# A change to a kernel

A Trainium2 kernel in Tile. Each change is traced through the code before it is run; then its result is given, and at the end why.

## The inputs

From the reference program:

~~~python
D_MODEL = 1024
BATCH = 1
SEQ = 1024
DEPTH = 1
MEM_LEN = 256
N_MLSTM_HEADS = 4
MLSTM_HEAD_DIM = 128
MLSTM_WIDTH = N_MLSTM_HEADS * MLSTM_HEAD_DIM
CONV_WIDTH = 4
MLSTM_CHUNK = 128
N_DIFF_HEADS = 4
DIFF_QK_DIM = 64
DIFF_V_DIM = 2 * DIFF_QK_DIM
DIFF_WIDTH = N_DIFF_HEADS * DIFF_V_DIM
Q_BLOCK = 128
N_MEM_HEADS = 4
MEM_HEAD_DIM = 128
MEM_WIDTH = N_MEM_HEADS * MEM_HEAD_DIM
MIX_WIDTH = MLSTM_WIDTH + DIFF_WIDTH + MEM_WIDTH
IN_WIDTHS = (MLSTM_WIDTH, MLSTM_WIDTH, MLSTM_WIDTH,
             2 * N_DIFF_HEADS * DIFF_QK_DIM, 2 * N_DIFF_HEADS * DIFF_QK_DIM, DIFF_WIDTH, DIFF_WIDTH,
             MEM_WIDTH, MEM_WIDTH)
IN_WIDTH = 4608
NORM_EPS = 1e-6
_first_inputs = first_inputs
_narrow_inputs = first_inputs
DEPTH_2 = 2
N_MIXERS = 2
SSM_GROUP = 16
SSM_GROUPS = D_MODEL // SSM_GROUP
SSM_STATE = 64
CONV_WIDTH_2 = 3
FFN_HIDDEN = ((8 * D_MODEL + 3 * 256 - 1) // (3 * 256)) * 256
N_SSM_LAYERS = (DEPTH_2 + 1) // 2
N_CONV_LAYERS = DEPTH_2 // 2
def setup_inputs(seed=0):
    out = dict(first_inputs(seed))
    for name, value in second_inputs(seed + 1).items():
        if name != "x":
            out[name + "_2"] = value
    return out
def setup_inputs(seed=0):
    import zlib
    import numpy as np
    out = dict(_drawn_inputs(seed))
    spreads = {}
    factors = {'norm1_g_2': 8.0,
     'norm2_g_2': 8.0,
     'b_ada_2': 8.0,
     'ssm_a_re_2': 64.0,
     'ssm_a_im_2': 64.0,
     'ssm_log_step_2': 64.0,
     'ssm_b_re_2': 64.0,
     'ssm_b_im_2': 64.0,
     'ssm_c_re_2': 64.0,
     'ssm_c_im_2': 64.0,
     'ssm_d_2': 8.0,
     'ssm_w_out_2': 8.0,
     'conv_w_in_2': 3.141,
     'conv_w_2': 3.107,
     'conv_w_out_2': 3.113,
     'w_ffn_in_2': 4.044,
     'w_ffn_out_2': 4.039,
     'final_g_2': 7.932}
    for name, (base, spread) in spreads.items():
        noise = np.random.default_rng([zlib.crc32(name.encode()), seed]).standard_normal(out[name].shape)
        drawn = base * np.exp(spread * noise) if base else spread * noise
        out[name] = __import__('jax').numpy.asarray(drawn.astype(out[name].dtype))
    for name, factor in factors.items():
        out[name] = (out[name] * factor).astype(out[name].dtype)
    return out
~~~

## The kernel

This version passes the check below. Parts that the changes do not touch are left out, as marked.

~~~python
import math
from contextlib import ExitStack
import numpy as np
import concourse.bass as bass
import concourse.tile as tile
from concourse import mybir
F32 = mybir.dt.float32
F32R = mybir.dt.float32r
I32 = mybir.dt.int32
AF = mybir.ActivationFunctionType
ALU = mybir.AluOpType
AX = mybir.AxisListType
P = 128
T = 1024
HT = 512
NB = 8
EPS = 1e-6
NEG = -1.0e30
NF = 22
LAG, PRE, HB, TAIL, STEP = 2, 2, 5, 6, 2
COLS = {"mem_norm_g": 8, "norm_g": 8, "conv_w": 16, "conv_b": 4, "mnorm_g": 4, "skip_m": 4,
        "dnorm_g": 4, "final_g": 8, "final_g_2": 8, "c": 8, "norm1_g": 16, "norm2_g": 16, "conv_w2": 24}
FGROUPS = [(0, 5), (5, 10), (10, 14), (14, 18), (18, 22)]
class Env:
    def __init__(self, ctx, tc, d, out):
        self.ctx, self.tc, self.nc, self.d, self.out = ctx, tc, tc.nc, d, out
        nc = self.nc
        self.const = ctx.enter_context(tc.tile_pool(name="const", bufs=1))
        self.wp = None
        self.ps = None
        self.np_ = ctx.enter_context(tc.tile_pool(name="np", bufs=1))
        self.bg, self.pin = [], False
        self.dr = ctx.enter_context(
            tc.tile_pool(name="dr", bufs=1, space=bass.MemoryType.DRAM))
        c = self.const
        self.ident = c.tile([P, P], F32, name="ident")
        self.ones = c.tile([P, P], F32, name="ones")
        nc.vector.memset(self.ones, 1.0)
        self.ones_r = c.tile([P, P], F32R, name="ones_r")
        nc.scalar.activation(self.ones_r, self.ones, AF.Copy)
        self.ident_r = c.tile([P, P], F32R, name="ident_r")
        self.cols = c.tile([P, sum(COLS.values())], F32, name="cols")
        self.mag8 = c.tile([P, 32], F32, name="mag8")
        self.mhalf = c.tile([P, 8], F32, name="mhalf")
        nc.vector.memset(self.mhalf, -0.5)
    def first(self):
        self.nc.sync.dma_start(out=self.cols, in_=self.d["cols"])
        self.nc.sync.dma_start(out=self.ident, in_=self.d["c_ident"])
        self.nc.scalar.activation(self.ident_r, self.ident, AF.Copy)
    def t2(self, name, dt=F32, w=HT):
        return self.np_.tile([P, w], dt, tag="t2", name=name, bufs=6)
    def tick(self):
        while self.bg:
            try:
                next(self.bg[0])
                return
            except StopIteration:
                self.bg.pop(0)
    def drain(self):
        while self.bg:
            self.tick()
    def psum(self, bufs):
        if self.ps is not None:
            self.ps.release()
        self.ps = None
        if bufs:
            self.ps = self.tc.alloc_tile_pool(name="ps", bufs=1, space=bass.MemoryType.PSUM,
                                              reuse_waits="tile")
            self.psb = bufs
    def mm(self, tag="mm", name="mm", shape=(P, HT)):
        return self.ps.tile(list(shape), F32, tag=tag, name=name, bufs=self.psb[tag])
    def act(self, *a, **k):
        i = self.nc.scalar.activation(*a, **k)
        if self.pin:
            self.tc.keep_in_program_order(i)
        return i
    def split(self, hi, lo, src):
        nc = self.nc
        self.act(hi, src, AF.Copy)
        nc.vector.tensor_tensor(out=lo, in0=src, in1=hi.bitcast(F32), op=ALU.subtract)
    def mm3(self, out, lhs, rhs, first, last):
        nc = self.nc
        (lh, ll), (rh, rl) = lhs, rhs
        nc.tensor.matmul(out, lh, rh, start=first, stop=False)
        nc.tensor.matmul(out, lh, rl, start=False, stop=False)
        nc.tensor.matmul(out, ll, rh, start=False, stop=last)
    def wraw(self, src, shape):
        raw = self.wp.tile([P] + list(shape), F32, tag="raw", name="wraw", bufs=self.rbufs)
        self.nc.sync.dma_start(out=raw, in_=src)
        return raw
    def wsplit(self, raw, shape):
        hi = self.wp.tile([P] + list(shape), F32R, tag="wh", name="wh", bufs=self.wbufs)
        lo = self.wp.tile([P] + list(shape), F32R, tag="wl", name="wl", bufs=self.wbufs)
        self.split(hi, lo, raw)
        return hi, lo
    def wload(self, src, shape):
        return self.wsplit(self.wraw(src, shape), shape)
    def plan(self, items):
        self.todo, self.ready = list(items), []
    def wnext(self, ahead=1, take=True):
        while self.todo and len(self.ready) <= ahead:
            self.ready.append(self.wload(*self.todo.pop(0)))
        return self.ready.pop(0) if take else None
    def weights(self, n, raw=3):
        self.wbufs, self.rbufs = n, raw
        self.wp = self.tc.alloc_tile_pool(name="wp", bufs=1, reuse_waits="tile")
    def col(self, key):
        o = 0
        for k, n in COLS.items():
            if k == key:
                return self.cols[:, o:o + n]
            o += n
    def colsum(self, accs, name, tag="aux", n=4):
        pc = self.mm(tag, name)
        for j in range(n):
            for i, acc in enumerate(accs):
                self.nc.tensor.matmul(pc[:, j:j + 1], acc[:, j * P:(j + 1) * P],
                                      self.ones[:, 0:1], start=(i == 0), stop=(i == len(accs) - 1))
        return pc
    def rstd(self, pc, pool, n, name):
        nc = self.nc
        v = pool.tile([P, 4], F32, tag="var", name=name + "v", bufs=4)
        nc.vector.tensor_scalar(out=v, in0=pc[:, 0:4], scalar1=1.0 / n, scalar2=EPS,
                                op0=ALU.mult, op1=ALU.add)
        r = pool.tile([P, 4], F32, tag="rstd", name=name + "r", bufs=4)
        nc.gpsimd.tensor_tensor(out=r, in0=v, in1=self.mhalf[:, 0:4], op=ALU.pow)
        return r
    def spread32(self, r, pool, name, tag="aux"):
        nc = self.nc
        dg = pool.tile([P, HT], F32, tag="t2", name=name + "dg", bufs=6)
        nc.vector.tensor_tensor(out=dg.rearrange("p (a b) -> p a b", b=P),
                                in0=self.ident.unsqueeze(1).to_broadcast([P, 4, P]),
                                in1=r.unsqueeze(2).to_broadcast([P, 4, P]), op=ALU.mult)
        R = self.mm(tag, name + "R")
        nc.tensor.matmul(R, self.ones, dg, start=True, stop=True)
        return R
    def spread(self, r, pool, name, tag="aux", n=4):
        nc = self.nc
        dh = pool.tile([P, HT], F32R, tag="t2", name=name + "dh", bufs=6)
        dl = pool.tile([P, HT], F32R, tag="t2", name=name + "dl", bufs=6)
        w = n * P
        for j in range(n):
            s = slice(j * P, (j + 1) * P)
            nc.vector.tensor_scalar(out=dh[:, s], in0=self.ident, scalar1=r[:, j:j + 1],
                                    scalar2=None, op0=ALU.mult)
            nc.vector.scalar_tensor_tensor(out=dl[:, s], in0=self.ident, scalar=r[:, j:j + 1],
                                           in1=dh[:, s].bitcast(F32), op0=ALU.mult,
                                           op1=ALU.subtract)
        R = self.mm(tag, name + "R")
        nc.tensor.matmul(R[:, 0:w], self.ones_r, dh[:, 0:w], start=True, stop=False)
        nc.tensor.matmul(R[:, 0:w], self.ones_r, dl[:, 0:w], start=False, stop=True)
        return R
class SqSum:
    def __init__(self, e, pool, name):
        self.e, self.pool, self.name, self.acc, self.new = e, pool, name, None, None
    def add(self, src, scale=1.0):
        e = self.e
        w = src.shape[-1]
        q = self.pool.tile([P, w], F32, tag="t2", name=self.name + "sq", bufs=6)
        e.act(q, src, AF.Square, scale=scale)
        if self.new is not None:
            if self.acc is None:
                self.acc = self.new
            else:
                e.nc.vector.tensor_tensor(out=self.acc, in0=self.acc, in1=self.new, op=ALU.add)
        self.new = q
    def parts(self):
        return [t for t in (self.acc, self.new) if t is not None]
def half(h):
    return slice(h * HT, (h + 1) * HT)
def order(n, tail):
    o = [(m, h) for m in range(n - tail) for h in range(2)]
    o += [(m, 0) for m in range(n - tail, n)] + [(m, 1) for m in range(n - tail, n)]
    return o
def phase_projections(e):
    nc, tc, d = e.nc, e.tc, e.d
    hpool = tc.alloc_tile_pool(name="hT", bufs=1, side="right", reuse_waits="tile")
    sp = tc.alloc_tile_pool(name="p1", bufs=18, reuse_waits="tile")
    np_ = tc.alloc_tile_pool(name="p1n", bufs=1, reuse_waits="tile")
    e.weights(3)
    def slot(shape, dt=F32, name="s"):
        return sp.tile(list(shape), dt, tag="s", name=name)
    e.psum({"mm": 4, "aux": 4})
    e.first()
    mg, ng = e.col("mem_norm_g"), e.col("norm_g")
    mx = [slot([P, 4, 256], name=f"mx{i}") for i in range(2)]
    for i in range(2):
        nc.sync.dma_start(out=mx[i], in_=d["memT"][:, 4 * i:4 * i + 4])
        if i == 0:
            wmk = {0: e.wraw(d["w_mk"][0], (8, P))}
    xb = [slot([P, T], name=f"x{b}") for b in range(NB)]
    hT = [tuple(hpool.tile([P, T], F32R, name=f"h{p}{b}", tag=f"h{p}{b}") for p in range(2))
          for b in range(NB)]
    def load_half(h):
        for b in range(NB):
            nc.sync.dma_start(out=xb[b][:, half(h)], in_=d["xT"][b, :, half(h)])
    wmk[1] = e.wraw(d["w_mk"][1], (8, P))
    load_half(0)
    wmk[2] = e.wraw(d["w_mk"][2], (8, P))
    e.pin = True
    wmk[0] = e.wsplit(wmk[0], (8, P))
    mT = [[slot([P, 4, 256], F32R, name=f"mT{i}{p}") for p in range(2)] for i in range(2)]
    for b in range(NB):
        g, c = mg[:, b:b + 1], b % 4
        src, (hi, lo) = mx[b // 4][:, c], [t[:, c] for t in mT[b // 4]]
# ... lines 206 to 208 left out
    def squares(h):
        sq = SqSum(e, e.np_, f"n0{h}")
        for b in range(NB):
            sq.add(xb[b][:, half(h)])
        return sq
    def norm_half(h, sq):
        r = e.rstd(e.colsum(sq.parts(), "cs"), e.np_, 1024.0, "n0")
        yield
        R = e.spread32(r, e.np_, "n0")
        for b in range(NB):
            t = e.t2("hx")
            nc.vector.scalar_tensor_tensor(out=t, in0=xb[b][:, half(h)], scalar=ng[:, b:b + 1],
                                           in1=R, op0=ALU.mult, op1=ALU.mult)
            e.split(hT[b][0][:, half(h)], hT[b][1][:, half(h)], t)
            if b % 2:
                yield
    km = e.dr.tile([P, 4, 256], F32, name="kmem")
    vm = e.dr.tile([P, 2, HT], F32, name="vmem")
    def mem_norm():
        q = [slot([P, 4, 256], name=f"mq{i}") for i in range(2)]
        for i in range(2):
            e.act(q[i], mx[i], AF.Square)
        nc.vector.tensor_tensor(out=q[0], in0=q[0], in1=q[1], op=ALU.add)
        nc.vector.tensor_tensor(out=q[0][:, 0:2], in0=q[0][:, 0:2], in1=q[0][:, 2:4], op=ALU.add)
        pc = e.colsum([q[0][:, i] for i in range(2)], "csm", n=2)
        nc.vector.memset(pc[:, 2:4], 1.0)
        r = e.rstd(pc, e.np_, 1024.0, "nm")
        Rm = slot([P, 256], name="Rm")
        nc.scalar.activation(Rm, e.spread(r, e.np_, "nm", n=2)[:, 0:256], AF.Copy)
        return r, Rm
    def mem_k(h4):
        pt = e.mm("mm", "pkm")
        for j in range(2):
            w = wmk[h4 + j] if h4 + j in wmk else e.wraw(d["w_mk"][h4 + j], (8, P))
            if h4 + j:
                w = e.wsplit(w, (8, P))
            for k in range(NB):
                e.mm3(pt[:, j * 256:(j + 1) * 256], (w[0][:, k], w[1][:, k]),
                      (mT[k // 4][0][:, k % 4], mT[k // 4][1][:, k % 4]), k == 0, k == NB - 1)
        return pt
    def mem_k_store(h4, pt):
        t = e.t2("kmt").rearrange("p (a b) -> p a b", a=2)
        nc.vector.tensor_tensor(out=t, in0=pt.rearrange("p (a b) -> p a b", a=2),
                                in1=Rm.unsqueeze(1).to_broadcast([P, 2, 256]), op=ALU.mult)
        nc.scalar.dma_start(out=km[:, h4:h4 + 2], in_=t)
# ... lines 254 to 287 left out
    wq = np_.tile([P, 4, P], F32, name="wq")
    nc.sync.dma_start(out=wq, in_=d["wqkv"][:, 0:4])
    wks = np_.tile([P, 4, P], F32, name="wks")
    nc.sync.dma_start(out=wks, in_=d["wqkv"][:, 4:8])
    nc.vector.tensor_scalar(out=wks, in0=wks, scalar1=float(P) ** -0.5, scalar2=None, op0=ALU.mult)
    wv = np_.tile([P, 4, P], F32, name="wv")
# ... lines 294 to 297 left out
    bif = np_.tile([36, 1], F32, name="bif")
    nc.sync.dma_start(out=bif, in_=d["b_if"])
    G = slot([P, T], name="G")
# ... lines 301 to 305 left out
    bmask = np_.tile([36, 4, 8], F32, name="bmask")[32:36]
    nc.sync.dma_start(out=bmask, in_=d["c_bmask"])
    tri = np_.tile([P, P], F32, name="tri")
    nc.sync.dma_start(out=tri, in_=d["c_tri"])
    def gemm_half(pt, w, h):
        for k in range(NB):
            e.mm3(pt, (w[0][:, k], w[1][:, k]),
                  (hT[k][0][:, half(h)], hT[k][1][:, half(h)]), k == 0, k == NB - 1)
    def proj(m, name):
        w = e.wnext()
        for h in range(2):
            pt = e.mm("mm", name)
            gemm_half(pt, w, h)
            yield h, pt
            e.tick()
    def proj_store(m, dst, func, scale=1.0):
        for h, pt in proj(m, f"pj{m}"):
            t = e.t2("st")
            nc.scalar.activation(t, pt, func, scale=scale)
            nc.sync.dma_start(out=dst[:, half(h)], in_=t)
    def proj_qk(nm, m0, sc):
        qk[nm] = e.dr.tile([4, P, T], F32, name=nm)
        for h4 in range(4):
            proj_store(m0 + h4, qk[nm][h4], AF.Copy, sc)
    def proj_tok(evac):
        w0, w1 = e.wnext(2), e.wnext()
        for tb in range(0, NB, 2):
            pt = e.mm("mm", "ptok")
            for j in range(2):
                tok = slice((tb + j) * P, (tb + j + 1) * P)
                e.tick()
                for k in range(NB):
                    w = w0 if k < 4 else w1
                    e.mm3(pt[:, j * 256:(j + 1) * 256], (hT[k][0][:, tok], hT[k][1][:, tok]),
                          (w[0][:, k % 4], w[1][:, k % 4]), k == 0, k == NB - 1)
            evac(tb, pt)
# ... lines 342 to 346 left out
    z0 = e.dr.tile([4, P, T], F32, name="zm")
# ... lines 348 to 360 left out
    for br, m0 in (("m", 8), ("d", 24), ("c", 32)):
        zs[br] = z0 if br == "m" else e.dr.tile([4, P, T], F32, name="z" + br)
        for h4 in range(4):
            if br == "m" and h4 < 2:
                continue
            proj_store(m0 + h4, zs[br][h4], AF.Silu)
# ... lines 367 to 369 left out
    for h4 in range(4):
# ... lines 371 to 388 left out
    yml = e.dr.tile([4, P, T], F32, name="y_m")
    sig = {}
    def head_pair_o(pr):
        to = [slot([P, 4, 256], name=f"o{pr}{q}") for q in range(2)]
        def evac(tb, pt):
            v = to[tb // 4][:, tb % 4:tb % 4 + 2].rearrange("p a b -> p (a b)")
            nc.scalar.activation(v, pt, AF.Tanh, scale=0.5)
            nc.vector.tensor_scalar(out=v, in0=v, scalar1=0.5, scalar2=0.5, op0=ALU.mult, op1=ALU.add)
        proj_tok(evac)
        sig[pr] = to
# ... lines 399 to 402 left out
    weff = np_.tile([P, 8, 36], F32, name="weff")
    pw = e.mm("aux", "pweff")
    for h4 in range(4):
# ... lines 406 to 408 left out
    for h4 in range(4):
# ... lines 410 to 414 left out
        for h4 in range(4):
# ... lines 416 to 433 left out
    amax = np_.tile([4, 8], F32, name="amax")
    nc.vector.tensor_reduce(out=amax, in_=c3(a), axis=AX.X, op=ALU.max)
    mnew = np_.tile([4, 8], F32, name="mnew")
    bend = np_.tile([4, 8], F32, name="bend")
# ... lines 438 to 440 left out
    mprev = np_.tile([4, 8], F32, name="mprev")
# ... lines 442 to 453 left out
    dec4 = np_.tile([4, 4, 8], F32, name="dec4")
# ... lines 455 to 459 left out
    dec = np_.tile([P, 32], F32, name="dec")
    nc.scalar.activation(dec, pdc[:, 0:32], AF.Copy)
    cols = np_.tile([P, 8, 68], F32, name="cols")
# ... lines 463 to 469 left out
    qk["qd"] = e.dr.tile([4, P, T], F32, name="qd")
    def proj_qd(h4):
        proj_store(12 + h4, qk["qd"][h4], AF.Copy, 64 ** -0.5)
    proj_qd(0)
    def head(h4, prev):
# ... lines 475 to 480 left out
        S = slot([P, 8, P], name="S")
        C = slot([P, 8, 129], name="C")
# ... lines 483 to 551 left out
        sm = lambda n: np_.tile([P, 8], F32, tag="sm", name=n, bufs=6)
# ... lines 553 to 575 left out
        def late():
# ... lines 577 to 580 left out
            for h in range(2):
                pt = e.mm("aux", "pyt")
                for c in range(4):
                    cc = h * 4 + c
                    dg = np_.tile([P, P], F32, tag="dg", name="dg", bufs=2)
# ... lines 586 to 596 left out
    for h4 in range(4):
# ... lines 598 to 604 left out
    vd = e.dr.tile([P, 8, 4, P], F32, name="vd")
    for pr in range(2):
        def evac(tb, pt, pr=pr):
            t = e.t2("st")
            nc.scalar.activation(t, pt, AF.Copy)
            nc.scalar.dma_start(out=vd[:, tb:tb + 2, 2 * pr:2 * pr + 2],
                              in_=t.rearrange("p (a b c) -> p a b c", a=2, b=2))
# ... lines 612 to 618 left out
def out_part(e, src, g, h, x, pair, done=None):
    nc, d = e.nc, e.d
    ys = []
    for h4 in range(4):
        ys.append(pair(src[h4][:, half(h)]))
        if h4 % 2:
            yield
    for m in range(NB):
        w = e.wload(d["w_out"][m, :, 4 * g:4 * g + 4], (4, P))
        if g == 0:
            nc.sync.dma_start(out=x[m][h], in_=d["xT"][m][:, half(h)])
        pt = e.mm("fm", "pout")
        for k in range(4):
            e.mm3(pt, (w[0][:, k], w[1][:, k]), ys[k], k == 0, k == 3)
        nc.vector.tensor_tensor(out=x[m][h], in0=pt, in1=x[m][h], op=ALU.add)
        if done:
            done(m, h)
        yield
def phase_attention(e, r1, x, done):
    nc, tc, d = e.nc, e.tc, e.d
    e.weights(3, 3)
    np_ = tc.alloc_tile_pool(name="p2n", bufs=1, reuse_waits="tile")
    sp = tc.alloc_tile_pool(name="p2", bufs=1, reuse_waits="tile")
    nb = {"op": 16, "raw": 3, "kv": 3, "p": 5, "pm": 2, "pmT": 2, "pT": 5, "ym": 8, "yraw": 2,
          "zd": 1, "zc": 1, "od": 2, "oy": 1}
    def slot(tag, shape, dt=F32, name="s"):
        return sp.tile(list(shape), dt, tag=tag, name=name, bufs=nb[tag])
    t2 = e.t2
    def sm(name, n=1):
        return np_.tile([P, n], F32, tag="sm", name=name, bufs=24)
    e.psum({"S": 3, "aux": 2, "mm": 1, "fm": 2})
    def pair_from(src, shape, tag, raw):
        r = slot(raw, [P] + list(shape), name="r" + tag)
        nc.sync.dma_start(out=r, in_=src)
        hi = slot(tag, [P] + list(shape), F32R, name=tag + "h")
        lo = slot(tag, [P] + list(shape), F32R, name=tag + "l")
        e.split(hi, lo, r)
        return hi, lo
    op = lambda src, shape=(HT,): pair_from(src, shape, "op", "raw")
    ypair = lambda src: pair_from(src, (HT,), "ym", "yraw")
    lam4 = np_.tile([64, 4], F32, name="lam4")
    nc.sync.dma_start(out=lam4, in_=d["lam"])
    lp = np_.tile([64, 2], F32, name="lp")
# ... lines 662 to 665 left out
    le = np_.tile([P, 2], F32, name="le")
    nc.scalar.activation(le, pl[:, 0:2], AF.Exp)
    lam_init = 0.8 - 0.6
    nlam = np_.tile([P, 1], F32, name="nlam")
    nc.vector.tensor_tensor(out=nlam, in0=le[:, 1:2], in1=le[:, 0:1], op=ALU.subtract)
    nc.vector.tensor_scalar(out=nlam, in0=nlam, scalar1=-lam_init, scalar2=None, op0=ALU.add)
    dg8 = np_.tile([P, 4], F32, name="dg8")
    nc.vector.tensor_scalar(out=dg8, in0=e.col("dnorm_g"), scalar1=1.0 - lam_init, scalar2=None, op0=ALU.mult)
    qmask = np_.tile([P, 256], F32R, name="qmask")
    qm = t2("qm")
    nc.sync.dma_start(out=qm[:, 0:256], in_=d["c_qmask"])
    nc.vector.tensor_copy(qmask, qm[:, 0:256])
    yd = e.dr.tile([4, P, T], F32, name="y_d")
    yc = e.dr.tile([4, P, T], F32, name="y_c")
    class Diff:
        def __init__(self, h4, hf):
            self.h4, self.hf = h4, hf
            self.q = op(r1["qk"]["qd"][h4][:, half(hf)])
            self.k = [op(r1["qk"]["kd"][h4][:, half(i)]) for i in range(hf + 1)]
            self.v = [op(r1["vd"][:, 4 * i:4 * i + 4, h4], (4, P)) for i in range(hf + 1)]
            self.il = sm("il", 4)
            self.od = slot("od", [P, HT], name="od")
        def stages(self, j):
            st, n = {}, j + 1
            w, j4 = n * P, j % 4
            def front():
                qs = slice(j4 * P, (j4 + 1) * P)
                qh, ql = self.q
                p = [slot("p", [P, T], name=f"p{m}") for m in range(2)]
                ls, nm = sm("ls", 2), sm("nm", 2)
                for m in range(2):
                    ms = slice(64 * m, 64 * m + 64)
                    n4 = sm("n4", 2) if w > HT else None
                    for c in range((w + HT - 1) // HT):
                        kh, kl = self.k[c]
                        wc = min(w - c * HT, HT)
                        o = e.mm("S", "pS")[:, 0:wc]
                        lastp = (c + 1) * HT >= w
                        nc.tensor.matmul(o, qh[ms, qs], kh[ms, 0:wc], start=True, stop=False)
                        nc.tensor.matmul(o, qh[ms, qs], kl[ms, 0:wc], start=False, stop=False)
                        nc.tensor.matmul(o, ql[ms, qs], kh[ms, 0:wc], start=False, stop=not lastp)
                        if lastp:
                            mw = 256 if wc >= 256 else P
                            nc.tensor.matmul(o[:, wc - mw:], e.ident_r, qmask[:, 256 - mw:256],
                                             start=False, stop=True)
                        am = nm[:, m:m + 1] if w <= HT else n4[:, c:c + 1]
                        nc.vector.tensor_scalar(out=p[m][:, c * HT:c * HT + wc], in0=o, scalar1=-1.0,
                                                scalar2=3.0e38, op0=ALU.mult, op1=ALU.min, accum_out=am)
                    if w > HT:
                        nc.vector.tensor_tensor(out=nm[:, m:m + 1], in0=n4[:, 0:1], in1=n4[:, 1:2],
                                                op=ALU.min)
                    nc.scalar.activation(p[m][:, 0:w], p[m][:, 0:w], AF.Exp, bias=nm[:, m:m + 1],
                                         scale=-1.0, accum_out=ls[:, m:m + 1])
                st["p"], st["ls"] = p, ls
            def mid():
                p, ls = st["p"], st["ls"]
                rr, beta = sm("rr"), sm("beta")
                nc.vector.reciprocal(self.il[:, j4:j4 + 1], ls[:, 0:1])
                nc.vector.reciprocal(rr, ls[:, 1:2])
                nc.vector.scalar_tensor_tensor(out=beta, in0=rr, scalar=ls[:, 0:1], in1=nlam,
                                               op0=ALU.mult, op1=ALU.mult)
                nc.vector.scalar_tensor_tensor(out=p[0][:, 0:w], in0=p[1][:, 0:w], scalar=beta,
                                               in1=p[0][:, 0:w], op0=ALU.mult, op1=ALU.add)
                if j % 2 == 0:
                    self.pT = [[slot("pT", [P, 4, 256], F32R, name=f"pT{i}{p_}") for p_ in range(2)]
                               for i in range((n + 4) // 4)]
                js = slice(j % 2 * P, (j % 2 + 1) * P)
                for k0 in range(0, n, 4):
                    k1 = min(k0 + 4, n)
                    ptr = e.mm("aux", "ptr")
                    for kb in range(k0, k1):
                        nc.tensor.transpose(ptr[:, (kb - k0) * P:(kb - k0 + 1) * P],
                                            p[0][:, kb * P:(kb + 1) * P], e.ident)
                    e.split(self.pT[k0 // 4][0][:, 0:k1 - k0, js], self.pT[k0 // 4][1][:, 0:k1 - k0, js],
                            ptr[:, 0:(k1 - k0) * P].rearrange("p (a b) -> p a b", b=P))
                st["pT"] = self.pT
            def values():
                if j % 2 == 0:
                    return
                pT = st["pT"]
                po = e.mm("mm", "po")
                for kb in range(n):
                    qo = 0 if kb < n - 1 else P
                    t, v = pT[kb // 4], self.v[kb // 4]
                    e.mm3(po[:, qo:256], (v[0][:, kb % 4], v[1][:, kb % 4]),
                          (t[0][:, kb % 4, qo:256], t[1][:, kb % 4, qo:256]), kb == 0, kb == n - 1)
                nc.scalar.activation(self.od[:, j4 // 2 * 256:(j4 // 2 + 1) * 256], po[:, 0:256], AF.Copy)
                if j4 == 3:
                    st["sq"] = t2("sqd")
                    nc.scalar.activation(st["sq"], self.od, AF.Square)
            def norm():
                if j4 < 3:
                    return
                od, il = self.od, self.il
                pc = e.colsum([st["sq"]], "csd")
                v, r = sm("v", 4), sm("r", 4)
                nc.vector.scalar_tensor_tensor(out=v, in0=il, scalar=1.0 / P, in1=il, op0=ALU.mult,
                                               op1=ALU.mult)
                nc.vector.tensor_tensor(out=v, in0=pc[:, 0:4], in1=v, op=ALU.mult)
                nc.vector.tensor_scalar(out=v, in0=v, scalar1=EPS, scalar2=None, op0=ALU.add)
                nc.gpsimd.tensor_tensor(out=r, in0=v, in1=e.mhalf[:, 0:4], op=ALU.pow)
                nc.vector.tensor_tensor(out=r, in0=r, in1=il, op=ALU.mult)
                st["r"] = r
                st["sz"] = slot("zd", [P, HT], name="szd")
                nc.sync.dma_start(out=st["sz"], in_=r1["zs"]["d"][self.h4][:, half(self.hf)])
            def gate():
                if j4 < 3:
                    return
                od = self.od
                R = e.spread32(st["r"], e.np_, "nd")
                nc.vector.scalar_tensor_tensor(out=od, in0=od, scalar=dg8[:, self.h4:self.h4 + 1],
                                               in1=R, op0=ALU.mult, op1=ALU.mult)
                nc.vector.tensor_tensor(out=od, in0=od, in1=st["sz"], op=ALU.mult)
                nc.sync.dma_start(out=yd[self.h4][:, half(self.hf)], in_=od)
            return [front, mid, values, norm, gate]
    class Mem:
        def __init__(self, h4, hf):
            self.h4, self.hf = h4, hf
            self.q = op(r1["qk"]["qc"][h4][:, half(hf)])
        def stages(self, i2):
            st = {}
            def front():
                qh, ql = self.q
                pS = e.mm("S", "pSm")
                pm = slot("pm", [P, 2, 256], name="pmem")
                for i in range(2):
                    j = (i2 * 2 + i) % 4
                    qs = slice(j * P, (j + 1) * P)
                    e.mm3(pS[:, i * 256:(i + 1) * 256], (qh[:, qs], ql[:, qs]),
                          (km[0][:, self.h4], km[1][:, self.h4]), True, True)
                mx_ = sm("mxm", 2)
                nc.vector.tensor_reduce(out=mx_, in_=pS.rearrange("p (a b) -> p a b", a=2), axis=AX.X,
                                        op=ALU.max, negate=True)
                ls = sm("lsm", 2)
                for i in range(2):
                    nc.scalar.activation(pm[:, i], pS[:, i * 256:(i + 1) * 256], AF.Exp,
                                         bias=mx_[:, i:i + 1], accum_out=ls[:, i:i + 1])
                nc.vector.reciprocal(ls, ls)
                for i in range(2):
                    nc.scalar.activation(pm[:, i], pm[:, i], AF.Copy, scale=ls[:, i:i + 1])
                st["pm"] = pm
            def mid():
                pm = st["pm"]
                ptr = e.mm("aux", "ptrm")
                for i in range(2):
                    for kb in range(2):
                        nc.tensor.transpose(ptr[:, (kb * 2 + i) * P:(kb * 2 + i + 1) * P],
                                            pm[:, i, kb * P:(kb + 1) * P], e.ident)
                if i2 % 2 == 0:
                    self.pT = slot("pmT", [P, 2, HT], name="pm")
                js = slice((i2 % 2) * 256, (i2 % 2 + 1) * 256)
                nc.scalar.activation(self.pT[:, :, js], ptr.rearrange("p (a b) -> p a b", a=2), AF.Copy)
            def values():
                if i2 % 2 == 0:
                    return
                pT = self.pT
                po = e.mm("mm", "pom")
                vs = slice(self.h4 * P, (self.h4 + 1) * P)
                for kb in range(2):
                    nc.tensor.matmul(po, vm[:, kb, vs], pT[:, kb], start=(kb == 0), stop=(kb == 1))
                sz = slot("zc", [P, HT], name="szc")
                nc.sync.dma_start(out=sz, in_=r1["zs"]["c"][self.h4][:, half(self.hf)])
                y = slot("oy", [P, HT], name="ycm")
                nc.vector.tensor_tensor(out=y, in0=po, in1=sz, op=ALU.mult)
                nc.sync.dma_start(out=yc[self.h4][:, half(self.hf)], in_=y)
            return [front, mid, values]
    lags = [0, LAG, LAG + 1, LAG + 2, LAG + 3]
    heads, todo, k = {}, {}, 0
    def run(i):
        for _, f in sorted(todo.pop(i, []), key=lambda v: v[0]):
            f()
    for m in range(NB):
        for h in range(2):
            x[m][h] = e.xp.tile([P, HT], F32, tag="x", name=f"x{m}{h}", bufs=18)
    e.bg += [out_part(e, r1["ym"], 0, h, x, ypair) for h in range(2)]
    for _ in range(PRE):
        e.tick()
    km = [slot("kv", [P, 4, 256], F32R, name="km") for _ in range(2)]
    for i in range(2):
        r = slot("raw", [P, 2, 256], name="rkv")
        c = slice(i * 2, (i + 1) * 2)
        nc.sync.dma_start(out=r, in_=r1["km"][:, c])
        e.split(km[0][:, c], km[1][:, c], r)
    vm = slot("kv", [P, 2, HT], name="vm")
    nc.sync.dma_start(out=vm, in_=r1["vm"])
    for hf in range(2):
        for h4 in range(4):
            for cls, i in ((Diff, 0), (Mem, 0), (Diff, 1), (Diff, 2), (Mem, 1), (Diff, 3)):
                if (cls, h4, hf) not in heads:
                    heads[cls, h4, hf] = cls(h4, hf)
                fs = heads[cls, h4, hf].stages(i + hf * (4 if cls is Diff else 2))
                for f, lag in zip(fs, lags):
                    todo.setdefault(k + lag, []).append((lag, f))
                run(k)
                e.tick()
                k += 1
        if hf == 0:
            e.bg += [out_part(e, yc, 2, 0, x, ypair), out_part(e, yd, 1, 0, x, ypair, done)]
    for i in range(len(lags) + LAG):
        if i == LAG:
            e.bg.append(out_part(e, yc, 2, 1, x, ypair))
        run(k)
        for _ in range(1 + 2 * (i > LAG)):
            e.tick()
        k += 1
    e.bg.append(out_part(e, yd, 1, 1, x, ypair, done))
    e.drain()
    sp.release()
    np_.release()
    e.wp.release()
TWO_PI_HI = 6.28125
TWO_PI_MID = 0.0019350051879882812
TWO_PI_LO = 2.0 * math.pi - TWO_PI_HI - TWO_PI_MID
MAGIC = 12582912.0
ECOL, WCOL, CCOL, TCOL = 1024, 1024, 1024, 1024
def ssm_tables(e, sp):
    nc, d = e.nc, e.d
    def slot(shape, name):
        return sp.tile([P] + list(shape), F32, tag="s", name=name)
    packs = []
    def sm(name, n=32):
        if not packs or packs[-1][1] + n > T:
            packs.append([slot([T], "pack"), 0])
        t, o = packs[-1]
        packs[-1][1] = o + n
        return t[:, o:o + n]
    tt = lambda o, a, b, op: nc.vector.tensor_tensor(out=o, in0=a, in1=b, op=op)
    ts = lambda o, a, s1, o1, s2=None, o2=None: (
        nc.vector.tensor_scalar(out=o, in0=a, scalar1=s1, scalar2=None, op0=o1) if o2 is None else
        nc.vector.tensor_scalar(out=o, in0=a, scalar1=s1, scalar2=s2, op0=o1, op1=o2))
    stt = lambda o, a, s, b, o1, o2: nc.vector.scalar_tensor_tensor(
        out=o, in0=a, scalar=s, in1=b, op0=o1, op1=o2)
    MUL, ADD, SUB = ALU.mult, ALU.add, ALU.subtract
    cin = sm("in", 96)
    nc.sync.dma_start(out=cin, in_=d["ssm_a"])
    lr, li, dt = cin[:, 0:32], cin[:, 32:64], cin[:, 64:96]
    ts(lr, lr, -1e-4, ALU.min)
    nc.scalar.activation(dt, dt, AF.Exp)
    mag, th, n, t = sm("mag"), sm("th"), sm("n"), sm("t")
    tt(mag, lr, dt, MUL)
    nc.scalar.activation(mag, mag, AF.Exp)
    tt(th, li, dt, MUL)
    ts(n, th, 1.0 / (2.0 * math.pi), MUL, MAGIC, ADD)
    ts(n, n, -MAGIC, ADD)
    for c in (TWO_PI_HI, TWO_PI_MID, TWO_PI_LO):
        stt(th, n, -c, th, MUL, ADD)
    pi = 3.1415925
    ts(th, th, pi, ALU.min, -pi, ALU.max)
    sn, cs = sm("sn"), sm("cs")
    stt(cs, th, -1.0, th, MUL, ALU.min)
    ts(cs, cs, math.pi / 2, ADD)
    nc.scalar.activation(sn, th, AF.Sin)
    nc.scalar.activation(cs, cs, AF.Sin)
    Pr, Pi = sm("Pr", 288), sm("Pi", 288)
    pr3 = Pr.rearrange("p (a k) -> p a k", k=9)
    pi3 = Pi.rearrange("p (a k) -> p a k", k=9)
    nc.vector.memset(pr3[:, :, 0], 1.0)
    nc.vector.memset(pi3[:, :, 0], 0.0)
    tt(pr3[:, :, 1], mag, cs, MUL)
    tt(pi3[:, :, 1], mag, sn, MUL)
    def cmul(outr, outi, ar, ai, br, bi, t1, t2, tt=tt):
        tt(t1, ar, br, MUL)
        tt(t2, ai, bi, MUL)
        tt(outr, t1, t2, SUB)
        tt(t1, ar, bi, MUL)
        tt(t2, ai, br, MUL)
        tt(outi, t1, t2, ADD)
    t1, t2 = sm("t1"), sm("t2")
    for k in range(2, 9):
        cmul(pr3[:, :, k], pi3[:, :, k], pr3[:, :, k - 1], pi3[:, :, k - 1],
             pr3[:, :, 1], pi3[:, :, 1], t1, t2)
    Rr, Ri = sm("Rr", 256), sm("Ri", 256)
    rr3 = Rr.rearrange("p (a k) -> p a k", k=8)
    ri3 = Ri.rearrange("p (a k) -> p a k", k=8)
    for s in range(8):
        nc.vector.tensor_copy(rr3[:, :, s], pr3[:, :, 7 - s])
        nc.vector.tensor_copy(ri3[:, :, s], pi3[:, :, 7 - s])
    qr, qi, den = sm("qr"), sm("qi"), sm("den")
    tt(t1, lr, lr, MUL)
    tt(t2, li, li, MUL)
    tt(den, t1, t2, ADD)
    nc.vector.reciprocal(den, den)
    ts(n, pr3[:, :, 1], -1.0, ADD)
    tt(t1, n, lr, MUL)
    tt(t2, pi3[:, :, 1], li, MUL)
    tt(qr, t1, t2, ADD)
    tt(qr, qr, den, MUL)
    tt(t1, pi3[:, :, 1], lr, MUL)
    tt(t2, n, li, MUL)
    tt(qi, t1, t2, SUB)
    tt(qi, qi, den, MUL)
    for _ in range(3):
        tt(mag, mag, mag, MUL)
    nc.vector.tensor_copy(e.mag8, mag)
    ur, ui = sm("ur", 32 * 7), sm("ui", 32 * 7)
    nc.vector.tensor_copy(ur[:, 0:32], cs)
    nc.vector.tensor_copy(ui[:, 0:32], sn)
    def csq(outr, outi, ar, ai):
        tt(t1, ar, ai, MUL)
        tt(t2, ai, ai, MUL)
        tt(n, ar, ar, MUL)
        tt(outr, n, t2, SUB)
        tt(outi, t1, t1, ADD)
    for _ in range(3):
        csq(ur[:, 0:32], ui[:, 0:32], ur[:, 0:32], ui[:, 0:32])
    for j in range(1, 7):
        a, b = slice(32 * j - 32, 32 * j), slice(32 * j, 32 * j + 32)
        csq(ur[:, b], ui[:, b], ur[:, a], ui[:, a])
    npr = sm("npr", 288)
    ts(npr, Pr, -1.0, MUL)
    npr3 = npr.rearrange("p (a k) -> p a k", k=9)
    yield
    bs = slot([2, 32, 16], "bsrc")
    nc.sync.dma_start(out=bs, in_=d["ssm_b"])
    bb = slot([2, 32, 16], "bbar")
    tb = slot([2, 32, 16], "tb")
    bc = lambda v: v.unsqueeze(2).to_broadcast([P, 32, 16])
    cmul(bb[:, 0], bb[:, 1], bs[:, 0], bs[:, 1], bc(qr), bc(qi), tb[:, 0], tb[:, 1])
    cc = slot([2, 32, 16], "cc")
    nc.sync.dma_start(out=cc, in_=d["ssm_c"])
    dcol = sm("dcol", 8)
    nc.sync.dma_start(out=dcol, in_=d["ssm_d"])
    dmask = sm("dmask", 16)
    nc.sync.dma_start(out=dmask, in_=d["c_dmask"])
    e.tab = [e.dr.tile([P, ECOL + WCOL + CCOL + TCOL], F32, name=f"tab{b}") for b in range(8)]
    e.toep = [e.dr.tile([P, 8, P], F32, name=f"toep{b}") for b in range(8)]
    last = None
    for b in range(8):
        yield
        q4 = slice(4 * b, 4 * b + 4)
        tmp = slot([2, HT], "tmp")
        E = slot([2, 4, P], "E")
        nc.vector.memset(E[:, 0, :, 0], 1.0)
        nc.vector.memset(E[:, 1, :, 0], 0.0)
        for j in range(7):
            w = 1 << j
            u = lambda v: v[:, 32 * j + 4 * b:32 * j + 4 * b + 4].unsqueeze(2).to_broadcast([P, 4, w])
            tv = lambda i: tmp[:, i, 0:4 * w].rearrange("p (a k) -> p a k", k=w)
            cmul(E[:, 0, :, w:2 * w], E[:, 1, :, w:2 * w], E[:, 0, :, 0:w], E[:, 1, :, 0:w],
                 u(ur), u(ui), tv(0), tv(1))
        nc.sync.dma_start(out=e.tab[b][:, 0:ECOL], in_=E.rearrange("p a b c -> p (a b c)"))
        yield
        v49 = lambda t: t[:, 0:576].rearrange("p (a k h) -> p a k h", a=4, k=9)
        tc_ = v49(tmp.rearrange("p a b -> p (a b)"))
        ca = [slot([T], f"ca{i}") for i in range(2)]
        CA = [v49(t) for t in ca]
        cv = lambda i: cc[:, i, q4].unsqueeze(2).to_broadcast([P, 4, 9, 16])
        pv = lambda v: v[:, q4].unsqueeze(3).to_broadcast([P, 4, 9, 16])
        tt(CA[0], cv(0), pv(pr3), MUL)
        tt(tc_, cv(1), pv(pi3), MUL)
        tt(CA[0], CA[0], tc_, SUB)
        tt(CA[1], cv(0), pv(pi3), MUL)
        tt(tc_, cv(1), pv(npr3), MUL)
        tt(CA[1], tc_, CA[1], SUB)
        CP = slot([2, 4, 16, 8], "cp")
        for i in range(2):
            nc.scalar.activation(CP[:, i].rearrange("p a h t -> p a t h"), CA[i][:, :, 1:9], AF.Copy)
        nc.sync.dma_start(out=e.tab[b][:, ECOL + WCOL:ECOL + WCOL + CCOL],
                          in_=CP.rearrange("p i a h t -> p (i a h t)"))
        yield
        W = slot([2, 4, P], "W")
        wv = lambda i: W[:, i].rearrange("p a (h s) -> p a h s", s=8)
        tw = lambda i: tmp[:, i].rearrange("p (a h s) -> p a h s", h=16, s=8)
        bv = lambda i: bb[:, i, q4].unsqueeze(3).to_broadcast([P, 4, 16, 8])
        rv = lambda v: v[:, q4].unsqueeze(2).to_broadcast([P, 4, 16, 8])
        cmul(wv(0), wv(1), bv(0), bv(1), rv(rr3), rv(ri3), tw(0), tw(1))
        bd = ca[0][:, 576:832].rearrange("p (i a h) -> p i a h", i=2, a=4)
        nc.vector.memset(bd, 0.0)
        for i in range(2):
            for g in range(2):
                nc.vector.tensor_copy(bd[64 * g:64 * g + 64, i, :, 16 * g:16 * g + 16],
                                      bb[64 * g:64 * g + 64, i, q4])
        def late(b=b, W=W, bd=bd, CA=CA, kp=ca[1][:, 576:816]):
            Wt = slot([4, 2, P], "Wt")
            for q2 in range(2):
                pw = e.mm("aux", "pwt")
                for i in range(2):
                    for c in range(2):
                        o = (i * 2 + c) * P
                        nc.tensor.transpose(pw[:, o:o + P], W[:, c, q2 * 2 + i], e.ident)
# ... lines 1046 to 1061 left out
        def turned(b=b):
            Tr, Tp = slot([8, 8, 16], "Tr"), slot([8, 16, 8], "Tp")
            nc.sync.dma_start(out=Tr, in_=e.toep[b])
            nc.scalar.activation(Tp.rearrange("p g h t -> p g t h"), Tr, AF.Copy)
            nc.sync.dma_start(out=e.tab[b][:, ECOL + WCOL + CCOL:],
                              in_=Tp.rearrange("p g h t -> p (g h t)"))
        if last is not None:
            yield
            last[0]()
# ... lines 1071 to 1079 left out
def ada(e, sp, L, name, mods, step):
    nc, d = e.nc, e.d
    cact = e.const.tile([P, 8], F32, name=name + "c")
    e.tc.keep_in_program_order(nc.scalar.activation(cact, e.col("c"), AF.Silu))
    row = e.dr.tile([48, P], F32, name=name + "row")
    for s in range(12):
        acc = sp.tile([P, HT], F32, tag="aacc", name="adacc", bufs=2)
        for k in range(8):
            w = sp.tile([P, HT], F32, tag="araw", name="wada", bufs=2)
# ... lines 1089 to 1109 left out
    m = e.const.tile([P, 48], F32, name=name)
# ... lines 1111 to 1117 left out
def rows(ap):
    return ap.rearrange("p (s c) -> p c s", s=8)
def toks(ap):
    return ap.rearrange("p (c s) -> p c s", s=8)
class Norm:
    def __init__(self, e, pool, name, tag="aux"):
        self.e, self.pool, self.name, self.tag = e, pool, name, tag
        self.sq = [SqSum(e, pool, f"{name}{h}") for h in range(2)]
    def add(self, h, src, scale=1.0):
        self.sq[h].add(src, scale)
class Next(Norm):
    def __init__(self, e, x, name, use):
        super().__init__(e, e.np_, name)
        self.x, self.use, self.late = x, use, []
    def done(self, m, h):
        if m < NB - 1:
            self.finish()
        self.add(h, self.x[m][h])
        if m == NB - 1:
            e = self.e
            r = e.rstd(e.colsum(self.sq[h].parts(), "cs"), e.np_, 1024.0, self.name)
            while self.late:
                self.finish()
            self.late.append(self.use(h, r))
    def finish(self, n=1):
        while self.late and n:
            try:
                next(self.late[0])
                n -= 1
            except StopIteration:
                self.late.pop(0)
class Norm2:
    def __init__(self, e, x, fg):
        self.e, self.x, self.fg = e, x, fg
        self.pool = e.tc.alloc_tile_pool(name="R12", bufs=1, reuse_waits="tile")
        self.n = [Norm(e, e.np_, f"n{i}") for i in range(2)]
        self.r1, self.R = {}, {}
    def row(self, r, name, pool):
        t = pool.tile([P, HT], F32, tag=name, name=name, bufs=2)
        self.e.nc.scalar.activation(t, self.e.spread32(r, self.e.np_, "R"), AF.Copy)
        return t
    def done(self, m, h):
# ... lines 1160 to 1164 left out
        p1, p2 = (e.colsum(n.sq[h].parts(), "cs") for n in self.n)
        r1 = self.r1[h] = e.rstd(p1, e.np_, 1024.0, "r1")
        v = e.np_.tile([P, 4], F32, tag="var", name="v2", bufs=4)
# ... lines 1168 to 1172 left out
    def rows1(self, pool):
        for h in range(2):
            self.R[0, h] = self.row(self.r1[h], "R1", pool)
class Ssm:
    nb = {"h": 2, "U": 4, "W": 2, "E": 3, "CT": 2, "D": 3, "t": 1, "z": 2, "S": 2, "ys": 2}
    def __init__(self, e, sp, sq, mod, x, n, fg):
        nc = e.nc
        self.e, self.sp, self.sq, self.mod, self.x, self.fg, self.R = e, sp, sq, mod, x, fg, n.R
        self.hS = [e.dr.tile([P, T], F32, name=f"hS{b}") for b in range(NB)]
        self.yS = [e.dr.tile([P, T], F32, name=f"yS{b}") for b in range(NB)]
        self.fgA = sp.tile([P, 8], F32, name="fgA")
        nc.vector.tensor_tensor(out=self.fgA, in0=fg, in1=mod[:, 8:16], op=ALU.mult)
    def slot(self, tag, shape, name, dt=F32):
        return (self.sq if tag in ("U", "CT", "S", "ys") else self.sp).tile([P] + list(shape), dt, tag=tag, name=name, bufs=self.nb[tag])
    def pre(self, b):
# ... lines 1188 to 1195 left out
        U = self.slot("U", [8, P], "U")
        nc.sync.dma_start(out=U, in_=self.hS[b].rearrange("(g h) (s c) -> (h s) g c", h=16, s=8))
        E, W, CT = (self.slot(t, s, t) for t, s in (("E", [2, 4, P]), ("W", [4, 2, P]), ("CT", [2, 8, P])))
# ... lines 1199 to 1201 left out
        D = self.slot("D", [4, P], "D")
# ... lines 1203 to 1206 left out
    def mid(self, b, st):
        e, nc = self.e, self.e.nc
        U, E, W, _, D = st
# ... lines 1210 to 1222 left out
    def turn(self, out, v, E, sign):
        nc = self.e.nc
        w = v.shape[-1]
        t = self.slot("t", [2, 4, P], "t")[:, :, :, 0:w]
        for o, i in ((out, 0), (t, 1)):
            nc.vector.tensor_tensor(out=o, in0=v, op=ALU.mult,
                                    in1=E[:, i, :, 0:w].unsqueeze(1).to_broadcast([P, 2, 4, w]))
        s, p = (ALU.subtract, ALU.add) if sign > 0 else (ALU.add, ALU.subtract)
        nc.vector.tensor_tensor(out=out[:, 0], in0=out[:, 0], in1=t[:, 1], op=s)
        nc.vector.tensor_tensor(out=out[:, 1], in0=out[:, 1], in1=t[:, 0], op=p)
    def post(self, b, st, z):
        e, nc = self.e, self.e.nc
        U, E, _, CT, _ = st
        S = self.slot("S", [2, 4, P], "rS")
# ... lines 1237 to 1239 left out
        py = [e.mm("py", f"py{i}") for i in range(2)]
# ... lines 1241 to 1252 left out
    def x2(self, b, h):
        e, x = self.e, self.x
        t = e.xp.tile([P, HT], F32, tag="x", name=f"x2{b}{h}", bufs=18)
        e.nc.vector.scalar_tensor_tensor(out=rows(t), in0=toks(x[b][h]), scalar=self.fg[:, b:b + 1],
                                         in1=toks(self.R[0, h]), op0=ALU.mult, op1=ALU.mult)
        x[b][h] = t
def pair(e, b, h, name):
    return tuple(e.hp[b >= HB].tile([P, HT], F32R, tag=f"h{b}{h}{p}", name=f"{name}{b}{h}{p}", bufs=1)
                 for p in range(2))
def gemm(e, w, hT, out, h):
    k = 0
    for wt in w:
        for i in range(wt[0].shape[1]):
            e.mm3(out, (wt[0][:, i], wt[1][:, i]), hT[k][h], k == 0, k == NB - 1)
            k += 1
def phase_mixer(e, mod, x, n, fg, nxt):
    nc, tc, d = e.nc, e.tc, e.d
    e.hp = [tc.alloc_tile_pool(name="hp0", bufs=1, side="right", reuse_waits="tile")]
    sp = tc.alloc_tile_pool(name="sp", bufs=1, reuse_waits="tile")
    sq = tc.alloc_tile_pool(name="sq", bufs=1, side="right", reuse_waits="tile")
# ... lines 1273 to 1275 left out
    def load(b, pool, tag):
        raw = pool.tile([P, T], F32, tag=tag, name="ry", bufs=1)
        nc.sync.dma_start(out=raw, in_=s.yS[b])
        yT[b] = [pair(e, b, h, "yT") for h in range(2)]
        for h in range(2):
            v = raw.rearrange("p (s c) -> p s c", s=8)[:, :, 64 * h:64 * h + 64]
            hi, lo = (t.rearrange("p (s c) -> p s c", s=8) for t in yT[b][h])
            e.split(hi, lo, v)
# ... lines 1284 to 1298 left out
    rp = tc.alloc_tile_pool(name="rp", bufs=1, reuse_waits="tile")
# ... lines 1300 to 1303 left out
    e.hp.append(tc.alloc_tile_pool(name="hp1", bufs=1, side="right", reuse_waits="tile"))
# ... lines 1305 to 1322 left out
class Normed(Next):
    def __init__(self, e, mod, i, x, name):
        super().__init__(e, x, name, self.pairs)
        self.mod, self.i = mod, i
        self.hT = [{} for _ in range(NB)]
    def pairs(self, h, r):
        nc, i = self.e.nc, self.i
        R = self.e.spread(r, self.e.np_, self.name)
        for b in range(NB):
            if b and b % STEP == 0:
                yield
            t = self.e.t2("hx")
            A = self.mod[:, 8 + 24 * i + b:9 + 24 * i + b]
            B = self.mod[:, 24 * i + b:24 * i + b + 1]
# ... lines 1337 to 1342 left out
def phase_ffn(e, L, mod, x, inp, nxt, mods=None):
    nc, d, hT = e.nc, e.d, inp.hT
    for gi, (f0, f1) in enumerate(FGROUPS):
        a = {}
        ws = {}
        seq = [(f, h) for f in range(f0, f1) for h in range(2)]
        if gi == 0:
            seq = [(f0, 0), (f0 + 1, 0), (f0, 1), (f0 + 1, 1)] + seq[4:]
        for f, h in seq:
            e.tick()
            if f not in ws:
                ws[f] = [e.wload(d["w_ffn_in"][L, f + NF * i], (8, P)) for i in range(2)]
                a[f] = tuple(e.ap.tile([P, T], F32R, tag=f"a{p}", name=f"a{p}", bufs=5) for p in range(2))
# ... lines 1356 to 1363 left out
        last = gi == len(FGROUPS) - 1
        if last and mods:
            e.drain()
            nxt.mod = mods[1]
# ... lines 1368 to 1370 left out
        for m, h in order(NB, TAIL if last else 0):
            if m // nm not in wo:
                g = m // nm * nm
                wo[m // nm] = e.wload(d["w_ffn_out"][L, g:g + nm, :, f0:f1].rearrange("m p f c -> p m f c"),
                                      (nm, nf, P))
            e.tick()
            pt = e.mm("mm", "po")
            w = [v[:, m % nm] for v in wo[m // nm]]
# ... lines 1379 to 1385 left out
def phase_conv(e, mod, x, inp, nxt):
# ... lines 1387 to 1391 left out
    for b, h in order(NB, 1):
        if b not in ws:
            ws[b] = [e.wload(d["conv_w_in"][b + 8 * i], (8, P)) for i in range(3)]
        cv = cvs[b, h] = e.ap.tile([P, HT], F32, tag="cv", name="cv", bufs=5)
        y = yb[b, h] = e.ap.tile([P, HT], F32, tag="yb", name="yb", bufs=16)
        bg = e.ap.tile([P, HT], F32, tag="bg", name="bg", bufs=2)
# ... lines 1398 to 1431 left out
class Final(Next):
    def __init__(self, e, x, fg2):
        super().__init__(e, x, "fin", self.store)
        self.fg2 = fg2
    def store(self, h, r):
        e = self.e
        R = e.spread(r, e.np_, self.name)
        for b in range(NB):
            if b and b % STEP == 0:
                yield
            t = e.t2("fin")
            e.nc.vector.scalar_tensor_tensor(out=t, in0=self.x[b][h], scalar=self.fg2[:, b:b + 1],
                                             in1=R, op0=ALU.mult, op1=ALU.mult)
            e.nc.sync.dma_start(out=e.out[b, :, half(h)], in_=t)
def program(ctx, tc, d, out):
# ... lines 1447 to 1450 left out
    e.xp = tc.alloc_tile_pool(name="x", bufs=1, side="right", reuse_waits="tile")
# ... lines 1452 to 1456 left out
    apool = tc.alloc_tile_pool(name="ada1", bufs=1, reuse_waits="tile")
    e.ap = tc.alloc_tile_pool(name="ap", bufs=1, reuse_waits="tile")
# ... lines 1459 to 1463 left out
    e.ap = tc.alloc_tile_pool(name="ap2", bufs=1, reuse_waits="tile")
# ... lines 1465 to 1467 left out
    e.ap = tc.alloc_tile_pool(name="ap3", bufs=1, reuse_waits="tile")
# ... lines 1469 to 1532 left out
def layout3(I, d):
# ... lines 1534 to 1544 left out
    d["c_dmask"] = f(np.tile(np.eye(16), (8, 1)))
# ... lines 1546 to 1559 left out
def kernel(**inputs):
    import concourse.bacc as _bacc
    from concourse.bass_utils import run_bass_kernel_spmd as _run
    I = {k: np.asarray(v) for k, v in inputs.items()}
# ... lines 1564 to 1568 left out
    for k, a in d.items():
        arrays["in_" + k] = a
        aps[k] = nc.dram_tensor("in_" + k, a.shape, mybir.dt.from_np(a.dtype), kind="ExternalInput").ap()
    out = nc.dram_tensor("out_0", (8, P, T), F32, kind="ExternalOutput").ap()
# ... lines 1573 to 1579 left out
~~~

## The check

Each version is built for the chip and then run in the instruction-level simulator with its race detector on. The run must end, and the outputs must be finite and agree with the reference within bounds. A version can fail by a data race, a semaphore race, a deadlock, NaN or inf, wrong values, a read of memory that it has not written, or a refusal by the build. The simulator fills memory that was never written with NaN and refuses most reads of bytes that still belong to an earlier tile. Tile gives a tile its slot at its first write; tiles of one tag take their slots in the order in which the code first writes them, while other ready work may be reordered; a deadlock over slots is found when the kernel is built.

## Change 1, to the kernel above

~~~diff
--- before.py
+++ after.py
@@ -850,7 +850,10 @@
     nc.sync.dma_start(out=vm, in_=r1["vm"])
     for hf in range(2):
         for h4 in range(4):
-            for cls, i in ((Diff, 0), (Mem, 0), (Diff, 1), (Diff, 2), (Mem, 1), (Diff, 3)):
+            seq = ((Diff, 0), (Mem, 0), (Diff, 1), (Diff, 2), (Mem, 1), (Diff, 3))
+            if hf and h4 == 3:
+                seq = sorted(seq, key=lambda v: v[0] is Mem)
+            for cls, i in seq:
                 if (cls, h4, hf) not in heads:
                     heads[cls, h4, hf] = cls(h4, hf)
                 fs = heads[cls, h4, hf].stages(i + hf * (4 if cls is Diff else 2))
~~~

### Trace

1. The diff has one hunk, in the `hf`/`h4` loop of `phase_attention`. It puts the six (class, index) pairs in `seq`. For `hf == 1`, `h4 == 3` it sorts them by `v[0] is Mem`, a stable sort, giving Diff 0,1,2,3, Mem 0,1. No tile shape or buffer count changes. Only emission order moves, for tags op, raw, p, pT, pm, pmT, sm, od, zd, zc, oy, t2 and PSUM tags S, aux, mm.

2. Step numbers. Six items per head and eight heads give k = 0..47, so the altered head has k = 42..47. Before: Diff 0 at 42, Mem 0 at 43, Diff 1 at 44, Diff 2 at 45, Mem 1 at 46, Diff 3 at 47. After: Diff at 42, 43, 44, 45 and Mem at 46, 47. With `LAG` 2, lags are 0, 2, 3, 4, 5. `run` sorts by lag, so at one k a `front` is emitted before a `mid`.

3. Is yc still written before it is read? Mem index 1 is now at 47, so its `values`, which stores `yc[3]` half 1, is at 50. The tail starts at k = 48, so i == 2 is k = 50. There the `out_part` generator is appended, then `run(50)` emits the store, then the tick runs. A generator body does not start before its first `next`, so the store precedes the load in the code. This closes.

4. The yd store by `gate` of Diff 3 moves from 52 to 50, and its reader is appended after the tail loop. The order only gets wider.

5. Tag op, 16 slots. Diff for hf 1 takes q 2, k 4, v 4, which is 10; Mem takes 2. At k = 42 the previous head's last fronts are already emitted, so its q, k and Mem q can go and only its 4 v tiles remain: 14 with the new ten. Mem's two come at 46, after the previous head's `values` at 44. This fits.

6. Tag pT, 5 slots. `mid` at j = 6 now falls at 46, ahead of `values` at j = 5, also 46. Earlier both fell at 47 in the same order. The blocked writers are the ACT/DVE splits; the releasing matmuls are on TensorE with inputs already produced by `mid` at j = 5, and their po needs tag mm, not pT. No cycle forms here.

7. Tag p, `"p": 5`. Each Diff `front` makes two p tiles, both live until `mid`, which reads them at `scalar_tensor_tensor(out=p[0]..., in0=p[1]..., scalar=beta`. Before the change at most four were live when a front was emitted: 42 and 44 overlap, then 44 and 45, then 45 and 47.

8. After the change, k = 43. The preceding head's Diff 3 was fronted at 41, so its `mid` is at 43. Diff 0 fronted at 42 and its `mid` is at 44. `run(43)` emits Diff 1's front first. Live p tiles: two from 41, two from 42, and `p[0]` of Diff 1, which is five. `p[1]` of Diff 1 is the sixth and needs the release of a tile from 41.

9. Can the later `mid` be scheduled ahead, as ready work may be? Its chain is `reciprocal(rr, ...)`, then `beta`, then the operation that updates `p[0]`. Both rr and beta come from `sm`, tag "sm". The rule for one tag is that first writes follow the code order.

10. Which sm tile lies between? For Diff 1, j = 5, n = 6, w = 768 > 512, so each m makes `n4 = sm("n4", 2)`. For m = 1, n4 is first written by `accum_out=am` of the same `tensor_scalar` whose `out` is `p[1][:, 0:512]`. That instruction precedes rr and beta of the mid at 43 in the code.

11. The cycle: `p[1]` needs a p slot; the slot needs the mid of the previous Diff 3; that mid needs rr and beta; those may take their first write only after n4 of m = 1; n4 is written by the instruction waiting for `p[1]`. The 24 sm slots do not matter, since order binds, not count. Nothing else frees p: the mid for the tiles of 42 comes later still and needs sm tiles too.

12. The same shape recurs at 44 (front j = 6 before mid j = 4) and at 45. The omitted lines do not alter tags p or sm inside these printed functions.

13. Weighing: yc, yd, op and pT close; the p/sm cycle is met at k = 43 on every schedule that keeps the per-tag order. The forecast is a slot deadlock found at build.

Verdict before the run: it deadlocks (chance of passing: 7 in 100).

### Result

The version deadlocked.

~~~text
DeadlockException: Deadlock detected!
Tile szd_8924 (needed by I-8925, InstDMACopy from kernel.py::770) is waiting for a slot of tag 'zd' of pool 'p2' (bufs=1); all of that tag's slots are held by szd_8761.
Tile p1_8497 (needed by I-8519, InstTensorScalarPtr from kernel.py::712) is waiting for a slot of tag 'p' of pool 'p2' (bufs=5); all of that tag's slots are held by p0_8299, p0_8432, p0_8496, p1_8300, p1_8433.
Tile pS_8628 (needed by I-8629, InstMatmult from kernel.py::704) is waiting for a slot of tag 'S' of pool 'ps' (bufs=3); all of that tag's slots are held by pS_8515, pS_8520, pS_8623.
Tile wh_9027 (needed by I-9029, InstActivation from kernel.py::73) is waiting for a slot of tag 'wh' (without tag= or offset=, a tile's tag is its name) of pool 'wp' (bufs=3); all of that tag's slots are held by wh_8967, wh_8987, wh_9007.
Tile wraw_9085 (needed by I-9086, InstDMACopy from kernel.py::89) is waiting for a slot of tag 'raw' of pool 'wp' (bufs=3); all of that tag's slots are held by wraw_9025, wraw_9045, wraw_9065.
Tile pout_9011 (needed by I-9012, InstMatmult from kernel.py::84) is waiting for a slot of tag 'fm' of pool 'ps' (bufs=2); all of that tag's slots are held by pout_8971, pout_8991.
If the tiles on a line above must be live at the same time, raise bufs= for their tag or give some of them another tag.
  line 1576, in kernel: with tile.TileContext(nc) as tc:
~~~

## Trying a fix

Steps 8 to 11 found it: p1_8497 is the sixth p tile, p0_8299/p1_8300 the pair from k = 41. The other five lines follow from that stall. The repair must emit each releasing `mid` before the competing `front`, which needs no sixth 4 KiB slot.

~~~diff
--- before.py
+++ after.py
@@ -833,5 +833,5 @@
     heads, todo, k = {}, {}, 0
     def run(i):
-        for _, f in sorted(todo.pop(i, []), key=lambda v: v[0]):
+        for _, f in sorted(todo.pop(i, []), key=lambda v: v[0] if i < 43 else -v[0]):
             f()
     for m in range(NB):
~~~

From step 43 on, `mid` releases two p tiles before the next `front` asks for two, so four are live against five slots, and rr and beta precede n4. The Diff-first order stays. The descending order also puts `values` ahead of `mid`, which eases pT. The stages at one step belong to different items and keep their own state in `st`. The yc store still precedes its reader at 50. A left-out ordering constraint or a scheduler choice remains the risk. Chance of passing: 88 in 100.

The patched version passed the check.

The run confirms that `-v[0]` from step 43 cures the fault for the check, also at steps 44 and 45; the patched version was not run on a chip. The Diff-first order stays. Given up is the emission of a `front` ahead of older stages; by the trace's counts, those other than `mid` need not have moved, which was not run. "The repair must emit" is too strict: by step 11's link, a tag of their own for `rr` and `beta` would also let the `mid` go first, which was not run either. It does not show that the other five lines came from the p stall. "keep their own state in `st`" is too wide: `self.pT`, `self.od` and `self.il` are shared per head.

## Why change 1 failed

The rule is the check's own: tiles of one tag are first written in the order in which the code writes them. The `tensor_scalar` of step 43 makes the first write of a p tile and of an sm tile. While it waits for a p slot it therefore also holds back the later first writes of tag sm, `rr` and `beta`, although the `mid` that makes them would free that p slot. No further sm slot would lift that. Before the change, Mem 0 stood between Diff 0 and Diff 1, so the `mid` of step 41 was emitted at 43, ahead of the next Diff `front` at 44.

On a chip. The build stops while the instructions are being ordered, so no program exists and nothing reaches a chip.

On a chip. The build stops while the instructions are being ordered, so no program exists and nothing reaches a chip.

The trace in hindsight. Steps 7 to 11 hold and decided it. The result settles step 8's count and that the build did not move the `mid` ahead. It does not print sm, so step 11's middle link rests on the ordering rule. The patched version agrees with it, since it leaves both tags' counts alone and only lets the older stages be emitted first, but it does not test that link apart from the p count. Step 12's repeats at 44 and 45 are not shown as separate stalls; the p line of the message names a tile of step 43 alone.

To carry over. When stages of a lagged pipeline are reordered, recount each tag's live tiles where consecutive fronts now precede the `mid` that frees them, and where the count exceeds the slots, check whether that `mid` first writes a tile of a tag that the blocked instruction, or one that waits for it, first writes earlier in the code.
